# A change to a kernel

A Trainium2 kernel in Tile. Each change is traced through the code before it is run; then its result is given, and at the end why.

## The inputs

From the reference program:

~~~python
D_MODEL = 1024
BATCH = 1
SEQ = 1024
DEPTH = 1
ATT_HEADS = 8
ATT_KV_HEADS = 2
ATT_HEAD_DIM = 64
ATT_GROUP = ATT_HEADS // ATT_KV_HEADS
WINDOW = 128
ATT_BLOCK = 128
RET_HEADS = 4
RET_KEY_DIM = 128
RET_VAL_DIM = 256
RET_CHUNK = 128
D_FF = -(-8 * D_MODEL // (3 * 256)) * 256
EPS = 1e-6
ATT_Q_W = ATT_HEADS * ATT_HEAD_DIM
ATT_KV_W = ATT_KV_HEADS * ATT_HEAD_DIM
RET_QK_W = RET_HEADS * RET_KEY_DIM
RET_V_W = RET_HEADS * RET_VAL_DIM
IN_WIDTHS = (ATT_Q_W, ATT_KV_W, ATT_KV_W, RET_QK_W, RET_QK_W, RET_V_W, RET_V_W, D_MODEL, D_MODEL)
D_IN = sum(IN_WIDTHS)
HEAD_DIM = 64
D_MIX = D_MODEL
D_ATTN = D_MIX // 2
D_SGU = D_MIX - D_ATTN
N_ATTN_HEADS = D_ATTN // HEAD_DIM
N_SGU_GROUPS = D_SGU // HEAD_DIM
SGU_GROUP_DIM = D_SGU // N_SGU_GROUPS
D_IN_PROJ = 3 * D_ATTN + 2 * D_SGU
DILATED_BRANCHES = ((128, 1), (512, 4), (2048, 16))
SGU_CHUNK = 128
D_FF_2 = 4 * D_MODEL
N_REL_BUCKETS = 32
REL_MAX_DISTANCE = 1024
RMS_EPS = 1e-6
LN_EPS = 1e-5
NEG_INF = -1e30
def setup_inputs(seed=0):
    out = dict(first_inputs(seed))
    for name, value in second_inputs(seed + 1).items():
        if name != "x":
            out[name + "_2"] = value
    return out
def setup_inputs(seed=0):
    import zlib
    import numpy as np
    out = dict(_drawn_inputs(seed))
    spreads = {}
    factors = {'norm_mix': 2.763,
     'att_sinks': 28.688,
     'ret_gn_gain': 6.773,
     'norm_ffn': 3.451,
     'sgu_ln_b_2': 5.431}
    for name, (base, spread) in spreads.items():
        noise = np.random.default_rng([zlib.crc32(name.encode()), seed]).standard_normal(out[name].shape)
        drawn = base * np.exp(spread * noise) if base else spread * noise
        out[name] = __import__('jax').numpy.asarray(drawn.astype(out[name].dtype))
    for name, factor in factors.items():
        out[name] = (out[name] * factor).astype(out[name].dtype)
    return out
~~~

## The kernel

This version passes the check below. Parts that the changes do not touch are left out, as marked.

~~~python
from collections import deque
from contextlib import ExitStack
import numpy as np
import concourse.bass as bass
import concourse.tile as tile
from concourse import mybir
from concourse._compat import with_exitstack
F32 = mybir.dt.float32
F32R = mybir.dt.float32r
AF = mybir.ActivationFunctionType
ALU = mybir.AluOpType
PSUM = bass.MemoryType.PSUM
DRAM = bass.MemoryType.DRAM
P = 128
D = 1024
SEQ = 1024
# ... lines 17 to 21 left out
BIG = 3.0e38
# ... lines 23 to 25 left out
L_CLS = 512
L_BAND = 384
L_BIAS = L_CLS + L_BAND
def _constants():
    c = {}
    ident = np.eye(P, dtype=np.float32)
# ... lines 32 to 70 left out
class Act:
# ... lines 72 to 80 left out
    def pair(self, kp, half):
        if (kp, half) not in self.t:
            self.t[(kp, half)] = (
                self.k.S(f"{self.name}h{kp}_{half}", [P, 2, 512], F32R),
                self.k.S(f"{self.name}l{kp}_{half}", [P, 2, 512], F32R),
            )
        return self.t[(kp, half)]
# ... lines 88 to 96 left out
class Rows:
# ... lines 98 to 100 left out
    def turn(self, t):
# ... lines 102 to 104 left out
        z, th, o = self.xn.pop(t), t // 4, (t % 4) * P
# ... lines 106 to 110 left out
        for q in range(2):
            tp = k.PT("tp")
# ... lines 113 to 131 left out
    def half(self, kt, th):
        hi, lo = self.keep[{(0, 0): 1, (1, 0): 2, (0, 1): 8, (1, 1): 4}[kt // 4, th]][kt % 4 // 2]
# ... lines 134 to 139 left out
class Kern:
    NS = 43
    def __init__(self, ctx, tc, a):
        self.tc, self.nc, self.a = tc, tc.nc, a
        self.cp = ctx.enter_context(tc.tile_pool(name="cp", bufs=1))
        self.sp = ctx.enter_context(tc.tile_pool(name="sp", bufs=self.NS))
        self.rp = ctx.enter_context(tc.tile_pool(name="rp", bufs=2))
        self.hp = ctx.enter_context(tc.tile_pool(name="hp", bufs=6))
        self.mp = ctx.enter_context(tc.tile_pool(name="mp", bufs=24))
        self.pm = ctx.enter_context(tc.tile_pool(name="pm", bufs=4, space=PSUM))
        self.pt = ctx.enter_context(tc.tile_pool(name="pt", bufs=3, space=PSUM))
        self.pv = ctx.enter_context(tc.tile_pool(name="pv", bufs=1, space=PSUM))
        self.dp = ctx.enter_context(tc.tile_pool(name="dp", bufs=1, space=DRAM))
        self.n = 0
        self.pend, self.act = deque(), []
        self.parts, self.own_load = {}, {}
# ... lines 156 to 165 left out
    def nm(self, s):
        self.n += 1
        return f"{s}_{self.n}"
    def S(self, name, shape=(P, 1024), dt=F32):
        return self.sp.tile(list(shape), dt, tag="s", name=self.nm(name))
    def H(self, name, shape=(P, 512), dt=F32):
        return self.hp.tile(list(shape), dt, tag="h", name=self.nm(name))
    def M(self, name, n):
        return self.mp.tile([P, 8], F32, tag="m", name=self.nm(name))[:, :n]
# ... lines 175 to 179 left out
        return self.pt.tile([P, 4, P], F32, tag="tp", name=self.nm(name))
    def PV(self, name):
        return self.pv.tile([P, 512], F32, tag="pv", name=self.nm(name))
# ... lines 183 to 188 left out
        for _ in range(self.new if new is None else new):
# ... lines 190 to 207 left out
    def add_piece(self, key, ck, shape, src):
        def emit(r):
            hi = self.S("wh", shape, F32R)
            lo = self.S("wl", shape, F32R)
# ... lines 212 to 218 left out
    def split(self, hi, lo, s, late=False):
# ... lines 220 to 259 left out
        for _ in range(2):
# ... lines 261 to 274 left out
    def t2_chunk(self, wa, ca, wb, cb, keys):
# ... lines 276 to 278 left out
        vb = wb[:, cb : cb + P].rearrange("(k p) c -> p k c", p=P)
# ... lines 280 to 349 left out
    def d_chunks(self, w, k0, m, key, order, cols=(0, 512), n=512, late=False):
# ... lines 351 to 356 left out
        at = {1: (0, 0), 3: (1, 1), 7: (0, 1), 2: (1, 0)}
# ... lines 358 to 372 left out
        def piece(p, j):
            ks = slice(per * j, min(per * j + per, m))
# ... lines 375 to 383 left out
            def emit(r):
# ... lines 385 to 397 left out
                lo = self.S("wl", shape, F32R)
# ... lines 399 to 414 left out
    def s_group(self, ps, w, ops, first):
        nc = self.nc
        hi, lo = w
# ... lines 418 to 421 left out
    def s_run(self, op, pairs, at={}):
# ... lines 423 to 486 left out
    def t_group(self, ps, w, X, half, kts, cs=0):
        nc = self.nc
        hi, lo = w
# ... lines 490 to 505 left out
    def m_group(self, ps, X, t, ws, mid=None):
# ... lines 507 to 520 left out
        nc.gpsimd.tensor_scalar(v, ssq, scale, eps, op0=ALU.mult, op1=ALU.add)
# ... lines 522 to 528 left out
        nc.scalar.activation(xn, xt, AF.Square, accum_out=ssq)
# ... lines 530 to 569 left out
        for k0, m in self.dchunks:
# ... lines 571 to 581 left out
        for k0, m in self.echunks:
            self.d_chunks(a["w_ff2_2"][0], k0, m, f"e{k0}", ORD_M)
    def run(self):
# ... lines 585 to 587 left out
        self.ident = self.cp.tile([P, P], F32, name="ident")
# ... lines 589 to 604 left out
        for step in "10sst111":
# ... lines 606 to 652 left out
    def small_columns(self):
# ... lines 654 to 657 left out
        tp = self.PT("tp")
# ... lines 659 to 662 left out
    def block1(self, X):
# ... lines 664 to 696 left out
        aq = [None] * 4
# ... lines 698 to 722 left out
        ak, avt, av = kv.pop("k"), kv.pop("v"), self.S("av")
        kv.clear()
        def av_tr():
            for h in range(2):
                tp = self.PT("tp")
# ... lines 728 to 773 left out
        for i in range(8):
# ... lines 775 to 777 left out
            for half in range(2):
                sl = slice(512 * half, 512 * half + 512)
                po = self.PM("ao")
# ... lines 781 to 798 left out
        def gate_load():
            if finals:
                i, th = finals.popleft()
                t, sl = self.S("gm", [P, 2, 512]), slice(512 * th, 512 * th + 512)
# ... lines 803 to 830 left out
        def wo_evac(p, s, ps):
            th, ch = self.OUT[p]
            t = 4 * th + s
            sl = res[t][:, 512 * ch : 512 * ch + 512]
# ... lines 835 to 843 left out
    def ffn1(self, X, x1_d):
# ... lines 845 to 871 left out
        def gate_ev(i):
            def ev(th, c, ps, add):
                t = self.S("sg", [P, 2, 512]) if (i + c, 1 - th) not in sg else sg[i + c, 1 - th][1]
                sl = t[:, th, :]
# ... lines 876 to 882 left out
        def up_ev(i):
            def ev(th, c, ps, add):
                sl, t = sg[i + c, th]
# ... lines 886 to 915 left out
        for ci, (k0, m) in enumerate(self.dchunks):
# ... lines 917 to 920 left out
            def evac(p, s, ps):
                th, ch = self.OUT[p]
                t = 4 * th + s
                sl = res[t][:, 512 * ch : 512 * ch + 512]
                nc.vector.tensor_tensor(sl, ps, sl, ALU.add)
                if last:
                    if p == 2 and s == 0:
                        self.pend.append(self.sgu_tables())
                    if p in (2, 4):
                        self.pend.append(self.final_chain(res[t], t, gf, gm, x2_d[t], Z.xn))
# ... lines 931 to 934 left out
            self.d_run(f"d{k0}", k0, m, ORD_M, evac)
        self.block2(Z, x2_d)
    def pieces8(self, key):
        ws = [self.get(f"{key}_{s}") for s in range(4)]
        return [(kt, ws[kt // 2][0][:, kt % 2, :], ws[kt // 2][1][:, kt % 2, :]) for kt in range(8)]
    OUT = {1: (0, 0), 5: (1, 1), 6: (0, 1), 3: (0, 1), 7: (1, 1), 2: (0, 0), 4: (1, 0)}
    def d_queue(self, mid_d, chunks):
        self.mid_d, self.mid_rows, self.a_ready = mid_d, {}, {}
        self.a_todo = deque((c, k0, m, kept, p, j) for c, k0, m, o, kept in chunks for p in o for j in range((m + 1) // 2))
        self.a_rows = deque((k0 + m * kh + 2 * j, min(2, m - 2 * j), th) for c, k0, m, o, kept in chunks
# ... lines 945 to 948 left out
    def a_load(self, n=1):
        for _ in range(n):
# ... lines 951 to 954 left out
    def a_split(self, force=False, s=0):
        if not self.a_todo:
            return
        c, k0, m, kept, p, j = self.a_todo[0]
        if not force and self.a_done - self.a_used >= self.a_ahead - s % 2 * 2:
            return
        q = {(kh, th): (k0 + m * kh + 2 * j, th) for kh in range(2) for th in range(2)}
# ... lines 962 to 970 left out
        hi, lo = self.S("midh", [P, n, 512], F32R), self.S("midl", [P, n, 512], F32R)
# ... lines 972 to 983 left out
        elif p == 6:
            op(y, y, x[0], ALU.subtract)
        elif p == 3:
            op(y, x[0], y, ALU.subtract)
        elif p == 7:
            op(y, x[0], x[1], ALU.subtract)
        self.split(hi, lo, y, late=True)
# ... lines 991 to 993 left out
        self.a_ready[c, p, j] = hi, lo
    def part(self, p, s):
        th, ch = self.OUT[p]
        k = th, ch, s // 2
        if p in (2, 5, 6):
            if k not in self.parts:
                self.parts[k] = self.S("yp", [P, 2, 512])
            return self.parts[k][:, s % 2, :]
        return (self.parts.pop(k) if s % 2 else self.parts[k])[:, s % 2, :]
    def d_first(self):
        self.a_load(2)
        for _ in range(2):
            yield
            yield
            self.a_split(True)
        self.flush()
    def d_run(self, key, c, m, order, evac, feat=False, n=512, keep=None):
# ... lines 1011 to 1014 left out
        for p in order:
# ... lines 1016 to 1023 left out
            W = [self.get(f"{key}:{p}_{j}") for j in range(-(-m // per))]
            if p == 1 or p == order[0]:
                acc[p] = [self.PM("da") for _ in range(n // P if feat else 4)]
            elif p in (5, 2):
                acc[p] = ([self.PT("db").rearrange("p a b -> p (a b)") for _ in range(3)] + [self.PV("db")])[: n // P if feat else 4]
            else:
                acc[p] = acc[5 if p == 3 else 1]
            for s in range(len(acc[p])):
                ps = acc[p][s]
                for kt in range(m):
# ... lines 1034 to 1037 left out
                    nc.tensor.matmul(ps, xh, wh, start=(kt == 0 and p in (1, 5, 2)), stop=False, skip_group_check=True)
                    nc.tensor.matmul(ps, xh, wl, start=False, stop=False, skip_group_check=True)
                    nc.tensor.matmul(ps, xl, wh, start=False, stop=(kt == m - 1), skip_group_check=True)
# ... lines 1041 to 1046 left out
    def final_chain(self, xt, t, gf, gm, x2_d, done):
        nc = self.nc
        xn = self.S("xn")
        ssq = self.M("ssq", 1)
        nc.scalar.activation(xn, xt, AF.Square, accum_out=ssq)
        r = yield from self.rstd(ssq, 1, 1.0 / D, EPS)
        nc.vector.scalar_tensor_tensor(xt, xt, r, gf, op0=ALU.mult, op1=ALU.mult)
        nc.sync.dma_start(x2_d, xt)
        yield
        ssq = self.M("ssq", 1)
        nc.scalar.activation(xn, xt, AF.Square, accum_out=ssq)
        r = yield from self.rstd(ssq, 1, 1.0 / D, EPS)
        nc.vector.scalar_tensor_tensor(xn, xt, r, gm, op0=ALU.mult, op1=ALU.mult)
        done[t] = xn
    def query_operand(self):
        nc = self.nc
        q = {}
        def put(h, ps):
            q[h] = t = self.S("qst", [P, 2, 512], F32R)
            for s in range(2):
                pr = slice(64 * s, 64 * s + 64)
                nc.scalar.copy(t[pr, s, :], ps[pr, :])
            for s in range(2):
# ... lines 1070 to 1102 stand in the diff
        nh = nk // P
# ... lines 1104 to 1110 stand in the diff
            for j in range(2):
                h, x = 4 * s + 2 * u + j, 2 * s + j
                nc.vector.tensor_tensor_reduce(
                    out=z[:, x, :nk], in0=sc[s][:, 256 * j : 256 * j + nk], in1=self.alibi[h][:, c0:], scale=-0.125,
                    scalar=self.nsink[:, h : h + 1], op0=ALU.add, op1=ALU.min, accum_out=nm[:, x : x + 1])
                nc.scalar.activation(z[:, x, :nk], z[:, x, :nk], AF.Exp, bias=nm[:, x : x + 1], scale=-1.0,
                                     accum_out=den[:, x : x + 1])
        sk = self.sink.rearrange("p (s r) -> p s r", s=2)[:, :, 2 * u : 2 * u + 2]
        nc.vector.tensor_tensor(es.rearrange("p (s r) -> p s r", s=2), nm.rearrange("p (s r) -> p s r", s=2), sk, ALU.add)
        nc.scalar.activation(es, es, AF.Exp)
        yield
        nc.vector.tensor_tensor(den, den, es, ALU.add)
        nc.vector.reciprocal(den, den)
        pT = self.S("pT", [P, 8, P])
        for s in range(2):
            tp = self.PT("tp")
            for j in range(2):
                for e in range(nh):
                    nc.tensor.transpose(tp[:, j * nh + e, :], z[:, 2 * s + j, e * P : e * P + P], self.ident)
            dst = pT[:, 2 * nh * s : 2 * nh * (s + 1), :]
            if s == 0:
                nc.scalar.copy(dst, tp[:, : 2 * nh, :])
            else:
                nc.vector.tensor_copy(dst, tp[:, : 2 * nh, :])
        yield
        pv = self.PV("pv")
        for s in range(2):
            for j in range(2):
                x = 2 * s + j
                for e in range(nh):
                    kb = n - nh + 1 + e
                    nc.tensor.matmul(pv[:, 64 * x : 64 * x + 64], pT[:, x * nh + e, :],
                                     av[:, kb * P + 64 * s : kb * P + 64 * s + 64], start=(e == 0), stop=(e == nh - 1))
        at = self.H("at", [P, 2, 2, 64])
        nc.vector.tensor_tensor(
            at.rearrange("p j s d -> p s j d"), pv[:, 0:256].rearrange("p (s j d) -> p s j d", s=2, j=2),
            den.rearrange("p (s j) -> p s j", s=2)[:, :, :, None].to_broadcast([P, 2, 2, 64]), ALU.mult)
        yield
        tp = self.PM("tq").rearrange("p (a b) -> p a b", b=P)
        for j in range(2):
            nc.tensor.transpose(tp[:, j, :], at[:, j].rearrange("p s d -> p (s d)"), self.ident)
        hi, lo = att.pair(u, n // 4)
        att.missing.discard(2 * n + u)
        o = (n % 4) * P
        nc.scalar.copy(hi[:, :, o : o + P], tp[:, 0:2, :])
        nc.vector.tensor_tensor(lo[:, :, o : o + P], tp[:, 0:2, :], hi[:, :, o : o + P].bitcast(F32), ALU.subtract)
    def queue_retention(self, heads, qk, rg_d, rows):
        parts = [self.retention(h, *qk[h], rg_d, rows) for h in heads]
        for gens in zip(*parts):
            self.pend.extend(gens)
    def retention(self, h, qd, kT, rg_d, rows):
# ... lines 1162 to 1166 left out
        def vload():
            for b in range(2):
# ... lines 1169 to 1171 left out
                v.append(t.rearrange("p t c -> p (t c)"))
            yield
        def chunk(c):
            cs = slice(c * P, c * P + P)
            vc = v[c // 4][:, 256 * (c % 4) : 256 * (c % 4) + 256]
            tp = self.PT("tp")
            nc.tensor.matmul(tp[:, 0, :], kT[:, cs], qd[:, cs], start=True, stop=True)
            if c < 7:
                nc.tensor.transpose(tp[:, 1, :], kT[:, cs], self.ident)
            sd = self.H("sd", [P, 2, P])
            nc.vector.tensor_tensor(sd[:, 0, :], tp[:, 0, :], g_dec, ALU.mult)
            if c < 7:
                nc.vector.tensor_scalar(sd[:, 1, :], tp[:, 1, :], self.dk[:, h : h + 1], None, op0=ALU.mult)
            yield
            if c % 4 == 0:
                st["o"][c // 4] = self.S("ro", [P, 4, 256])
            if c == 0:
                st["mv"] = self.mp.tile([P, 8, 2], F32, tag="mv", name=self.nm("mv"), bufs=4)
            ps = self.PS("po")
            po, kv = ps[:, 0:256], ps[:, 256:512]
            nc.tensor.matmul(po, sd[:, 0, :], vc, start=True, stop=(c == 0))
            if c > 0:
                nc.tensor.matmul(po, qd[:, cs], st["S"], start=False, stop=True)
            if c < 7:
                nc.tensor.matmul(kv, sd[:, 1, :], vc, start=True, stop=True)
                new = self.hp.tile([P, 256], F32, tag="st", name=self.nm("st"), bufs=4)
                if c == 0:
                    nc.vector.tensor_copy(new, kv)
                else:
                    nc.vector.scalar_tensor_tensor(new, st["S"], gc, kv, op0=ALU.mult, op1=ALU.add)
                st["S"] = new
            o = st["o"][c // 4][:, c % 4, :]
            nc.scalar.copy(o, po)
            bs = self.M("bs", 6)
# ... lines 1206 to 1208 left out
        def finish():
            yield
            r = yield from self.rstd(st["mv"][:, :, 1], 8, 1.0, EPS)
            sg = [self.S("sgr") for _ in range(2)]
# ... lines 1213 to 1216 left out
            for c in range(8):
                o = st["o"][c // 4][:, c % 4, :]
                nc.vector.tensor_scalar(o, o, st["mv"][:, c, 0:1], r[:, c : c + 1], op0=ALU.subtract, op1=ALU.mult)
                if c % 4 == 3:
                    yield
            for half in range(2):
                for f in range(2):
                    tp = self.PT("tp")
                    for s in range(4):
                        nc.tensor.transpose(tp[:, s, :], st["o"][half][:, s, f * P : f * P + P], self.ident)
                    sl = slice(512 * half, 512 * half + 512)
                    nc.vector.scalar_tensor_tensor(
                        rows[2 * h, half][:, f, :], tp.rearrange("p a b -> p (a b)"), self.gn2[:, 2 * h + f : 2 * h + f + 1],
                        sg[f][:, sl], op0=ALU.mult, op1=ALU.mult)
                    yield
            self.ret_heads -= 1
        return [vload()] + [chunk(c) for c in range(8)] + [finish()]
    def bias_build(self):
# ... lines 1235 to 1242 left out
        for lo, hi in ((0, L_CLS), (L_CLS, L_BIAS)):
            ps = self.PS("bias")
            nc.tensor.matmul(ps[0:8, : hi - lo], rb, oh[:, lo:hi], start=True, stop=True)
            nc.vector.scalar_tensor_tensor(R[:, lo:hi], ps[0:8, : hi - lo], 8.0, rw[:, lo:hi], op0=ALU.mult, op1=ALU.add)
        d1 = dp.tile([8, L_BIAS], F32, name="bias_d1")
        nc.sync.dma_start(d1, R)
        d2 = dp.tile([8, P, L_BIAS], F32, name="bias_d2")
        nc.sync.dma_start(d2, bass.AP(tensor=d1.tensor, offset=d1.offset, ap=[[L_BIAS, 8], [0, P], [1, L_BIAS]]))
        self.bias_d = d2
    def bias_load(self, off, n, name, heads=range(8)):
        d2 = self.bias_d
        per = 1024 // n
        tiles = []
        for h0 in heads[::per]:
            m = per
            t = self.S(name, [P, m, n])
            src = bass.AP(tensor=d2.tensor, offset=d2.offset + h0 * P * L_BIAS + off + 127,
                          ap=[[L_BIAS - 1, P], [P * L_BIAS, m], [1, n]])
            self.nc.sync.dma_start(t, src)
            tiles += [t[:, i, :] for i in range(m)]
        return tiles
    def block2(self, Z, x2_d):
# ... lines 1265 to 1267 left out
        v_d = dp.tile([SEQ, 512], F32, name="v_d")
# ... lines 1269 to 1274 left out
        def vz_evac(p, s, ps):
# ... lines 1276 to 1279 left out
            if p in (2, 5, 6):
                nc.scalar.copy(self.part(p, s), ps)
            elif ch == 0:
                f = self.H("vt")
                if p == 1:
                    nc.vector.tensor_tensor(f, ps, self.part(p, s), ALU.add)
                else:
                    nc.scalar.copy(f, ps)
                nc.sync.dma_start(v_d[t * P : (t + 1) * P, :], f)
            else:
# ... lines 1290 to 1292 left out
                self.pend.append(self.sgu_tile(t, g, wsT, bT, mix_d, left))
# ... lines 1294 to 1298 left out
        def zu_evac(p, s, ps):
# ... lines 1300 to 1310 left out
            if p in (2, 5, 6):
                nc.scalar.copy(self.part(p, s), ps)
# ... lines 1313 to 1315 left out
                nc.vector.tensor_tensor(g, ps, self.part(p, s), ALU.add)
                src = g
            nc.scalar.activation(g, src, AF.Gelu_apprx_tanh)
            mx = mix[ch, th][:, s, :]
            v = mx.rearrange("p (b t) -> p b t", t=P)
            nc.vector.scalar_tensor_tensor(v, v, self.lng[:, i : i + 1], bT[:, i, :].unsqueeze(1).to_broadcast([P, 4, P]),
                                           op0=ALU.mult, op1=ALU.add)
            nc.vector.tensor_tensor(g, g, mx, ALU.mult)
            nc.sync.dma_start(sgu_d[i][:, 512 * th : 512 * th + 512], g)
            if s:
                del mix[ch, th]
# ... lines 1327 to 1341 stand in the diff
            th, ch = self.OUT[p]
            if p in (2, 5, 6):
                nc.scalar.copy(self.part(p, s), ps)
                return
            src = ps
            if p != 4:
                src = self.H("f")
                nc.vector.tensor_tensor(src, ps, self.part(p, s), ALU.add)
# ... lines 1350 to 1366 stand in the diff
        self.d_run("qk", "qk", 4, ORD_V, qk_evac, feat=True, keep=Z.keep)
# ... lines 1368 to 1381 stand in the diff
        sq = self.mp.tile([P, 8, 2], F32, tag="mv", name="msq", bufs=4)
        def wp_group(t, ch, wl):
            if ch == 0:
                ys.append(self.S("y"))
            ps = self.PM("wp")
            self.m_group(ps, MX, t, wl)
            if ch == 0 or t >= 5:
                self.tick()
            sl = ys[t][:, 512 * ch : 512 * ch + 512]
            nc.scalar.activation(self.H("junk"), ps, AF.Square, accum_out=sq[:, t, ch : ch + 1])
            nc.vector.tensor_tensor(sl, ps, gpo[:, 512 * ch : 512 * ch + 512], ALU.mult)
        lead = 13
        gpo = self.bcast("gpo", a["g_post_mix_2"][0])
        self.low = nc.gpsimd
        wl = None
        for u in range(2):
            for n in range(NT):
# ... lines 1399 to 1404 stand in the diff
                    self.ahead += 1
                    self.tick()
                if i >= lead:
                    if i == lead:
                        wl = pieces("wp0")
                    self.ahead = 0
                    wp_group(i - lead, 0, wl)
                if i == 13:
                    self.pend.append(self.sgu_in(1, sgu_d, MX))
        gpf = self.bcast("gpf", a["g_pre_ffn_2"][0])
        x3_d = [dp.tile([P, 1024], F32, name=f"x3_d{t}") for t in range(NT)]
# ... lines 1416 to 1421 left out
        for ch in range(2):
            if ch == 1:
                wl = pieces("wp1")
            for t in range(NT):
                if ch == 0 and t < 2 * NT - lead:
                    continue
                if ch == 1:
                    xt = self.S("x2")
                    nc.sync.dma_start(xt, x2_d[t])
                    xs.append(xt)
# ... lines 1432 to 1436 left out
                if ch == 1:
                    self.pend.append(self.post_chain(ys[t], xs[t], t, sq, gpf, x3_d[t], X3.xn))
# ... lines 1439 to 1443 left out
    def post_chain(self, y, xt, t, sq, gpf, x3_d, done):
        nc = self.nc
        ssq = self.M("ssq", 1)
        nc.vector.tensor_tensor(ssq, sq[:, t, 0:1], sq[:, t, 1:2], ALU.add)
        r = yield from self.rstd(ssq, 1, 1.0 / D, EPS)
        nc.vector.scalar_tensor_tensor(xt, y, r, xt, op0=ALU.mult, op1=ALU.add)
        nc.sync.dma_start(x3_d, xt)
        yield
        ssq = self.M("ssq", 1)
        nc.scalar.activation(y, xt, AF.Square, accum_out=ssq)
        r = yield from self.rstd(ssq, 1, 1.0 / D, EPS)
        nc.vector.scalar_tensor_tensor(y, xt, r, gpf, op0=ALU.mult, op1=ALU.mult)
        done[t] = y
    def ffn2(self, X, x3_d, turned):
# ... lines 1458 to 1468 left out
        def ff_evac(p, s, ps):
# ... lines 1470 to 1472 left out
            if p in (2, 5, 6):
                nc.scalar.copy(self.part(p, s), ps)
# ... lines 1475 to 1481 left out
        self.d_queue(mid_d, [(k0, k0, m, ORD_M, False) for k0, m in self.echunks])
        self.s_run(X.ops, pairs, {
            len(pairs) - 3: lambda: self.pend.append(self.d_first()),
# ... lines 1485 to 1488 left out
        ys = [self.S("y2") for _ in range(NT)]
        for ci, (k0, m) in enumerate(self.echunks):
# ... lines 1491 to 1494 left out
            def evac(p, s, ps):
                th, ch = self.OUT[p]
                t = 4 * th + s
                sl = ys[t][:, 512 * ch : 512 * ch + 512]
                if ci == 0 and p in (ORD_M[0], 5, 6, 4):
                    nc.scalar.copy(sl, ps)
                else:
                    nc.vector.tensor_tensor(sl, ps, sl, ALU.add)
                if p in (7, 4) and not last:
                    self.a_load()
                if last and p in (3, 7):
                    xs[t] = self.S("x3")
                    nc.sync.dma_start(xs[t], x3_d[t])
                    sq[t] = q = self.M("osq", 2)
                    nc.scalar.activation(self.H("junk"), sl, AF.Square, accum_out=q[:, 0:1])
                    nc.gpsimd.tensor_scalar(q[:, 0:1], q[:, 0:1], 1.0 / D, EPS, op0=ALU.mult, op1=ALU.add)
                    yg[t] = self.S("yg")
                    nc.gpsimd.tensor_tensor(yg[t][:, 512 * ch : 512 * ch + 512], sl, gpo[:, 512 * ch : 512 * ch + 512], ALU.mult)
                if last and p in (2, 4):
                    nc.scalar.activation(self.H("junk"), sl, AF.Square, accum_out=sq[t][:, 1:2])
                    nc.vector.tensor_tensor(yg[t][:, 512 * ch : 512 * ch + 512], sl, gpo[:, 512 * ch : 512 * ch + 512], ALU.mult)
                    self.pend.append(self.out_chain(yg.pop(t), xs.pop(t), t, sq[t]))
            self.d_run(f"e{k0}", k0, m, ORD_M, evac)
        self.drain()
    def out_chain(self, yg, xt, t, sq):
        nc = self.nc
        r = yield from self.rstd(sq[:, 1:2], 1, 1.0 / D, sq[:, 0:1])
        for ch in range(2):
            sl = slice(512 * ch, 512 * ch + 512)
            if ch == 1 and t < 6:
                nc.scalar.activation(yg[:, sl], yg[:, sl], AF.Copy, scale=r)
                nc.gpsimd.tensor_tensor(yg[:, sl], yg[:, sl], xt[:, sl], ALU.add)
            else:
                nc.vector.scalar_tensor_tensor(yg[:, sl], yg[:, sl], r, xt[:, sl], op0=ALU.mult, op1=ALU.add)
            nc.sync.dma_start(self.a["out"][0][t * P : (t + 1) * P, sl], yg[:, sl])
    def sgu_tables(self):
# ... lines 1531 to 1539 left out
        yield
        for q in range(2):
            tp = self.PT("tp")
            for s in range(4):
                nc.tensor.transpose(tp[:, s, :], wsr[:, 4 * q + s, :], self.ident)
            nc.vector.tensor_copy(wsT[:, 4 * q : 4 * q + 4, :], tp)
            yield
        ps = self.PT("sgu")
        for g in range(8):
            nc.tensor.matmul(ps[64 * (g % 2) : 64 * (g % 2) + 64, g // 2, :], ones, wsT[:, g, :], start=True, stop=True)
        for k in range(4):
            nc.vector.scalar_tensor_tensor(bT[:, k, :], ps[:, k, :], self.lnb[:, k : k + 1], bT[:, k, :],
                                           op0=ALU.mult, op1=ALU.add)
    def sgu_tile(self, t, z, wsT, bT, mix_d, left):
        nc = self.nc
        bs, mv = self.M("bs", 6), self.M("mv", 2)
        nc.vector.bn_stats(bs, z)
        nc.vector.bn_aggr(mv, bs)
        r = yield from self.rstd(mv[:, 1:2], 1, 1.0, LN_EPS)
        yield
        nc.vector.tensor_scalar(z, z, mv[:, 0:1], r, op0=ALU.subtract, op1=ALU.mult)
        yield
        yield
        yield
        ps = self.PT("sgu")
        for g in range(8):
            pr = slice(64 * (g % 2), 64 * (g % 2) + 64)
            nc.tensor.matmul(ps[pr, g // 2, :], z[:, 64 * g : 64 * g + 64], wsT[:, g, :], start=True, stop=True)
        m = self.H("mx", [P, 4, P])
        nc.scalar.copy(m, ps)
        nc.sync.dma_start(mix_d[:, :, t * P : t * P + P].rearrange("k p t -> p k t"), m)
        left[0] -= 1
    def sgu_in(self, half, sgu_d, MX):
# ... lines 1573 to 1576 left out
        nxt = load(0)
        yield
        for i in range(4):
            r, nxt = nxt, (load(i + 1) if i < 3 else None)
            yield
            hi, lo = MX.pair(2 + i // 2, half)
            self.flush()
            self.split(hi[:, i % 2, :], lo[:, i % 2, :], r, late=True)
        self.flush()
        MX.missing -= {("s", 4 * half + t) for t in range(4)}
    def dil_quad(self, kind, where, u, qs, ks, vt, bias, cls_d, MX=None):
# ... lines 1588 to 1619 stand in the diff
            tp = self.PT("tp")
# ... lines 1621 to 1627 stand in the diff
                    nc.vector.tensor_copy(pT[:, 4:8, :], tp)
            else:
                for e, (o, w, _) in enumerate(segs):
                    src = tp.rearrange("p (x e) q -> p x e q", e=2)[0:w, :, e, :]
                    dst = pT[:, 4 * g : 4 * g + 4, :].rearrange("p (x e) q -> p x e q", e=2)[0:w, :, e, :]
                    if g == 0:
                        nc.scalar.copy(dst, src)
                    else:
                        nc.vector.tensor_copy(dst, src)
# ... lines 1637 to 1671 stand in the diff
            MX.missing.discard(n)
@with_exitstack
def kernel_body(ctx: ExitStack, tc: tile.TileContext, args: dict):
    with tc.manual_schedule():
        Kern(ctx, tc, args).run()
_INS = ['x', 'norm_mix', 'w_in', 'att_sinks', 'ret_gn_gain', 'w_att_o', 'w_ret_o', 'w_out', 'norm_ffn', 'w_gate',
        'w_up', 'w_down', 'final_norm', 'g_pre_mix_2', 'w_in_2', 'sgu_ln_g_2', 'sgu_ln_b_2', 'sgu_w_2', 'sgu_b_2',
        'w_out_2', 'g_post_mix_2', 'g_pre_ffn_2', 'w_ff1_2', 'w_ff2_2', 'g_post_ffn_2', 'rel_bias_2']
_OUT = (1, 1024, 1024)
def kernel(**inputs):
    import concourse.bacc as _bacc
# ... lines 1683 to 1687 left out
    for name, arr in data.items():
        arrays[f"in_{name}_dram"] = arr
        args[name] = nc.dram_tensor(f"in_{name}_dram", arr.shape, mybir.dt.from_np(arr.dtype), kind="ExternalInput").ap()
    args["out"] = nc.dram_tensor("out_0_dram", _OUT, F32, kind="ExternalOutput").ap()
# ... lines 1692 to 1695 left out
~~~

## The check

Each version is built for the chip and then run in the instruction-level simulator with its race detector on. The run must end, and the outputs must be finite and agree with the reference within bounds. A version can fail by a data race, a semaphore race, a deadlock, NaN or inf, wrong values, a read of memory that it has not written, or a refusal by the build. The simulator fills memory that was never written with NaN and refuses most reads of bytes that still belong to an earlier tile. Tile gives a tile its slot at its first write; tiles of one tag take their slots in the order in which the code first writes them, while other ready work may be reordered; a deadlock over slots is found when the kernel is built.

## Change 1, to the kernel above

~~~diff
--- before.py
+++ after.py
@@ -1070,33 +1070,34 @@
                 pr, po = slice(64 * s, 64 * s + 64), slice(64 - 64 * s, 128 - 64 * s)
                 nc.vector.tensor_tensor(t[po, s, :], ps[pr, :], t[pr, s, :].bitcast(F32), ALU.subtract)
         return q, put
-    def key_operand(self):
+    def key_operand(self, r=1):
         nc = self.nc
         k = [self.S("kst", dt=F32R) for _ in range(3)]
         def put(h, ps):
-            sl = slice(512 * h, 512 * h + 512)
+            w = 512 // r
+            v = [x.rearrange("p (r j) -> p r j", r=r)[:, :, w * h : w * h + w] for x in k]
+            ps = ps.rearrange("p (j r) -> p r j", r=r)
             for s in range(2):
                 pr = slice(64 * s, 64 * s + 64)
-                nc.scalar.copy(k[s][pr, sl], ps[pr, :])
+                nc.scalar.copy(v[s][pr], ps[pr])
             for s in range(2):
                 pr, po = slice(64 * s, 64 * s + 64), slice(64 - 64 * s, 128 - 64 * s)
-                nc.vector.tensor_tensor(k[2][pr, sl], ps[pr, :], k[s][pr, sl].bitcast(F32), ALU.subtract)
-                nc.scalar.copy(k[s][po, sl], ps[pr, :])
+                nc.vector.tensor_tensor(v[2][pr], ps[pr], v[s][pr].bitcast(F32), ALU.subtract)
+                nc.scalar.copy(v[s][po], ps[pr])
         return k, put
-    def scores(self, sc, qs, ks, q0, k0, step, nk):
-        nc = self.nc
-        qc = slice(q0 % 512, q0 % 512 + step * (P - 1) + 1, step)
-        kc = slice(k0, k0 + step * (nk - 1) + 1, step)
-        th = q0 // 512
+    def scores(self, sc, qs, ks, q, keys):
+        nc = self.nc
         for j in range(2):
             for s in range(2):
-                nc.tensor.matmul(sc[s][:, 256 * j : 256 * j + nk], qs[j][th][:, s, qc], ks[j][s][:, kc],
-                                 start=(j == 0), stop=False, skip_group_check=True)
+                for i, (o, n, f) in enumerate(keys):
+                    nc.tensor.matmul(sc[s][:, 256 * j + o : 256 * j + o + n], q(qs[j])[:, s], f(ks[j][s]),
+                                     start=(j == i == 0), stop=False, skip_group_check=True)
         for j in range(2):
-            for s in range(2):
-                pr = slice(64 * s, 64 * s + 64)
-                nc.tensor.matmul(sc[s][:, 256 * j : 256 * j + nk], qs[j][th][pr, s, qc], ks[j][2][pr, kc],
-                                 start=False, stop=(j == 1), skip_group_check=True)
+            for i, (o, n, f) in enumerate(keys):
+                for s in range(2):
+                    pr = slice(64 * s, 64 * s + 64)
+                    nc.tensor.matmul(sc[s][:, 256 * j + o : 256 * j + o + n], q(qs[j])[pr, s], f(ks[j][2])[pr],
+                                     start=False, stop=(j == 1 and i == len(keys) - 1), skip_group_check=True)
     def att1_quad(self, n, u, aq, ak, av, att):
         nc = self.nc
         nk = P if n == 0 else 2 * P
@@ -1104,7 +1105,9 @@
         k0 = max(0, (n - 1) * P)
         c0 = 2 * P - nk
         sc = [self.PS("sc") for _ in range(2)]
-        self.scores(sc, aq[2 * u : 2 * u + 2], [ak, ak], n * P, k0, 1, nk)
+        qo = n * P % 512
+        self.scores(sc, aq[2 * u : 2 * u + 2], [ak, ak], lambda t: t[n * P // 512][:, :, qo : qo + P],
+                    [(0, nk, lambda t: t[:, k0 : k0 + nk])])
         z = self.S("z", [P, 4, 256])
         nm, den, es = self.M("nm", 4), self.M("den", 4), self.M("es", 4)
         for s in range(2):
@@ -1327,15 +1330,29 @@
         self.ahead = 3
         self.d_run("zu", "zu", 4, ORD_V, zu_evac, feat=True, n=256, keep=Z.keep)
         vsrc = v_d.rearrange("(j r) c -> r j c", r=4)
-        def vc_load(c):
-            t = self.S("vc", [P, 2, 512])
-            nc.sync.dma_start(t, vsrc[c].rearrange("(b p) c -> p b c", p=P))
-            vc.append(t)
-        vc, cb = [], []
+        def v_slot(name, vs, u, i):
+            if i % 3 == 0:
+                t = self.S(name, [P, 3, 260])
+                nc.vector.memset(t.rearrange("p s (h d) -> p (s h) d", d=65)[:, :, 64:65], 1.0)
+                for k in range(3):
+                    vs[u, i + k] = t[:, k, :]
+            return vs[u, i].rearrange("p (h d) -> p h d", d=65)[:, :, 0:64]
+        def vc_load(u, i):
+            c, b = divmod(i, 2)
+            v = v_slot("vc", vc, u, i)
+            nc.sync.dma_start(
+                v, vsrc[c, P * b : P * b + P, 256 * u : 256 * u + 256].rearrange("p (h d) -> p h d", d=64))
+        def vb_load(u, m):
+            lo, hi = max(0, 32 * m - 16), min(256, 32 * m + 16)
+            v, w = v_slot("vb", vb, u, m), hi - lo
+            for c in range(4):
+                nc.sync.dma_start(
+                    v[c * w : c * w + w], vsrc[c, lo:hi, 256 * u : 256 * u + 256].rearrange("p (h d) -> p h d", d=64))
+        vc, vb, cb = {}, {}, []
         cls_d = dp.tile([SEQ, 2, 264], F32, name="cls_d")
         qs, ks, kput = [None] * 4, [None] * 4, [None] * 4
-        qput = [None] * 4
-        cls = [self.dil_quad("c", (c, qb), u, qs, ks, vc, cb, cls_d)
+        qput, qc = [None] * 4, [None] * 4
+        cls = [self.dil_quad("c", (c, qb), u, qc, ks, vc, cb, cls_d)
                for u in range(2) for qb in range(2) for c in range(4)]
         self.cap = next(i for i, p in enumerate(self.pieces) if p[0].startswith("wp0"))
         def qk_evac(p, s, ps):
@@ -1350,17 +1367,23 @@
             if ch == 0:
                 if p == 1:
                     qs[s], qput[s] = self.query_operand()
+                    qc[s] = {}
                 qput[s](th, src)
+                qc[s][th] = t = self.S("qc", [P, 2, 512], F32R)
+                for i in range(2):
+                    nc.gpsimd.tensor_copy(t[:, i, :].rearrange("p (r j) -> p r j", r=4),
+                                          qs[s][th][:, i, :].rearrange("p (j r) -> p r j", r=4))
             else:
                 if p == 3:
-                    ks[s], kput[s] = self.key_operand()
+                    ks[s], kput[s] = self.key_operand(4)
                 kput[s](th, src)
             if p == 7 and s == 0:
-                vc_load(0)
+                for i in range(3):
+                    vc_load(0, i)
                 cb.extend(self.bias_load(0, 384, "cb", range(4)))
             if p == 4 and s == 0:
-                for c in range(1, 4):
-                    vc_load(c)
+                for i in range(3, 8):
+                    vc_load(0, i)
             if p == 4 and s == 3:
                 self.pend.extend(cls)
         self.ahead = 3
@@ -1368,14 +1391,20 @@
         Z.keep.clear()
         self.ahead, self.cap = 0, 10 ** 9
         cb += self.bias_load(0, 384, "cb", range(4, 8))
+        for i in range(8):
+            vc_load(1, i)
         MX = MixAct(self, "mx", 8)
         MX.expect(range(NT))
         MX.expect(("s", t) for t in range(NT))
-        vb = [self.S("vb", [P, 2, 512]) for _ in range(5)]
         for m in range(9):
-            lo, hi = max(0, P * m - 64), min(SEQ, P * m + 64)
-            nc.sync.dma_start(vb[m // 2][0 : hi - lo, m % 2, :], v_d[lo:hi, :])
-        bb = self.bias_load(L_CLS, 256, "bb")
+            vb_load(0, m)
+        bb = []
+        for h in range(0, 8, 4):
+            b, t = self.bias_load(L_CLS, 256, "bn", range(h, h + 4)), self.S("bb", [P, 4, 256])
+            for i in range(4):
+                nc.gpsimd.tensor_copy(t[:, i, :].rearrange("p (g r j) -> p g r j", g=2, r=4),
+                                      b[i].rearrange("p (g j r) -> p g r j", g=2, r=4))
+                bb.append(t[:, i, :])
         while self.pend:
             self.pump()
         ys = []
@@ -1399,6 +1428,9 @@
                 self.pend.append(self.dil_quad("b", n, u, qs, ks, vb, bb, cls_d, MX))
                 self.pump()
                 i = NT * u + n
+                if i == 4:
+                    for m in range(9):
+                        vb_load(1, m)
                 if i == 7:
                     self.pend.append(self.sgu_in(0, sgu_d, MX))
                 if i in (5, 7, 9, 11):
@@ -1588,32 +1620,51 @@
         nc = self.nc
         if kind == "c":
             c, qb = where
-            q0, k0, step, nk, b0 = c + 512 * qb, c, 4, 256, 128 - 128 * qb
-            segs = [(0, P, vt[c][:, 0, :]), (P, P, vt[c][:, 1, :])]
+            q = lambda t: t[qb][:, :, P * c : P * c + P]
+            keys = [(0, 256, lambda t: t[:, 256 * c : 256 * c + 256])]
+            segs = [(e * P, P, vt[u, 2 * c + e]) for e in range(2)]
+            parts = [(0, 256, lambda b: b[:, 128 - 128 * qb : 384 - 128 * qb], lambda z: z)]
             co = self.H("co", [P, 264])
         else:
             n = where
-            lo, hi = max(0, P * n - 64), min(SEQ, P * n + 192)
-            q0, k0, step, nk, b0 = n * P, lo, 1, hi - lo, lo - (P * n - 64)
-            segs = []
-            for m in (n, n + 1):
-                a0, a1 = max(0, P * m - 64), min(SEQ, P * m + 64)
-                segs.append((a0 - lo, a1 - a0, vt[m // 2][0 : a1 - a0, m % 2, :]))
             x2 = self.S("xc", [P, 2, 264])
             nc.sync.dma_start(x2[:, 0, :], cls_d[n * P : n * P + P, u, :])
+            yield
             co = x2[:, 1, :]
+            q0 = P * (n % 4)
+            q = lambda t: t[n // 4][:, :, q0 : q0 + P]
+            k0, cut, k1 = max(0, 32 * n - 16), 32 * n + 16, min(256, 32 * n + 48)
+            segs = [(0, 4 * (cut - k0), vt[u, n]), (4 * (cut - k0), 4 * (k1 - cut), vt[u, n + 1])]
+            by_class = lambda t: t.rearrange("p (r j) -> p r j", r=4)
+            if k1 - k0 == 64:
+                keys = [(0, 256, lambda t: by_class(t)[:, :, k0:k1].rearrange("p r (g j) -> p g r j", g=2))]
+                parts = [(0, 256, lambda b: b, lambda t: t)]
+            else:
+                keys = [(o, w, lambda t, lo=k0 + o // 4, w=w: by_class(t)[:, :, lo : lo + w // 4]) for o, w, _ in segs]
+                parts = [(o, w, lambda b, e=e, at=(k0 + o // 4 + 16 - 32 * n) % 32, w=w:
+                          by_class(b[:, P * e : P * e + P])[:, :, at : at + w // 4], by_class)
+                         for e, (o, w, _) in enumerate(segs)]
         sc = [self.PS("sc") for _ in range(2)]
-        self.scores(sc, qs[2 * u : 2 * u + 2], ks[2 * u : 2 * u + 2], q0, k0, step, nk)
+        self.scores(sc, qs[2 * u : 2 * u + 2], ks[2 * u : 2 * u + 2], q, keys)
         z = self.S("z", [P, 4, 256])
+        nk = sum(w for _, w, _ in segs)
         for s in range(2):
             for j in range(2):
                 h, x = 4 * u + 2 * j + s, 2 * j + s
-                nmc = co[:, 256 + x : 257 + x]
-                nc.vector.tensor_tensor_reduce(
-                    out=z[:, x, :nk], in0=sc[s][:, 256 * j : 256 * j + nk], in1=bias[h][:, b0 : b0 + nk], scale=-0.125,
-                    scalar=BIG, op0=ALU.add, op1=ALU.min, accum_out=nmc)
-                nc.scalar.activation(z[:, x, :nk], z[:, x, :nk], AF.Exp, bias=nmc, scale=-1.0,
-                                     accum_out=co[:, 260 + x : 261 + x])
+                nm = co[:, 260 + x : 261 + x]
+                least = BIG if kind == "c" else x2[:, 0, 260 + x : 261 + x]
+                for o, w, fb, fz in parts:
+                    nc.vector.tensor_tensor_reduce(
+                        out=fz(z[:, x, o : o + w]), in0=fz(sc[s][:, 256 * j + o : 256 * j + o + w]), in1=fb(bias[h]),
+                        scale=-0.125, scalar=least, op0=ALU.add, op1=ALU.min, accum_out=nm)
+                    least = nm
+                nc.scalar.activation(z[:, x, :nk], z[:, x, :nk], AF.Exp, bias=nm, scale=-1.0)
+        if kind == "b":
+            d = self.M("d", 4)
+            nc.gpsimd.tensor_tensor(d, co[:, 260:264], x2[:, 0, 260:264], ALU.subtract)
+            nc.scalar.activation(d, d, AF.Exp)
+            v = x2[:, 0, 0:260].rearrange("p (h d) -> p h d", d=65)
+            nc.gpsimd.tensor_tensor(v, v, d[:, :, None].to_broadcast([P, 4, 65]), ALU.mult)
         yield
         pT = self.S("pT", [P, 8, P])
         for g in range(2):
@@ -1621,7 +1672,7 @@
             for x in range(2):
                 for e, (o, w, _) in enumerate(segs):
                     nc.tensor.transpose(tp[0:w, 2 * x + e, :], z[:, 2 * g + x, o : o + w], self.ident)
-            if kind == "c" or segs[0][1] == segs[1][1]:
+            if segs[0][1] == segs[1][1]:
                 if g == 0:
                     nc.scalar.copy(pT[:, 0:4, :], tp)
                 else:
@@ -1637,35 +1688,26 @@
         yield
         pv = self.PV("pv")
         for x in range(4):
-            h = 4 * u + x
             for e, (o, w, vv) in enumerate(segs):
-                nc.tensor.matmul(pv[:, 64 * x : 64 * x + 64], pT[0:w, 2 * x + e, :], vv[:, 64 * h : 64 * h + 64],
+                nc.tensor.matmul(pv[:, 65 * x : 65 * x + 65], pT[0:w, 2 * x + e, :], vv[0:w, 65 * x : 65 * x + 65],
                                  start=(e == 0), stop=(e == 1))
-        nc.vector.tensor_copy(co[:, 0:256], pv[:, 0:256])
         if kind == "c":
+            nc.scalar.copy(co[:, 0:260], pv[:, 0:260])
             nc.sync.dma_start(cls_d.rearrange("(j r) u c -> r j u c", r=4)[c, P * qb : P * qb + P, u, :], co)
             return
-        d, e = (self.mp.tile([P, 2, 4], F32, tag="d2", name=self.nm("d2"), bufs=6) for _ in range(2))
-        mn, rc = self.M("mn", 4), self.M("rc", 4)
-        nc.vector.tensor_tensor(mn, x2[:, 0, 256:260], x2[:, 1, 256:260], ALU.min)
-        nc.vector.tensor_tensor(d, mn[:, None, :].to_broadcast([P, 2, 4]), x2[:, :, 256:260], ALU.subtract)
-        nc.scalar.activation(e, d, AF.Exp)
-        yield
-        nc.vector.tensor_tensor(d, e, x2[:, :, 260:264], ALU.mult)
-        nc.vector.tensor_tensor(rc, d[:, 0, :], d[:, 1, :], ALU.add)
-        nc.vector.reciprocal(rc, rc)
-        nc.gpsimd.tensor_tensor(e, e, rc[:, None, :].to_broadcast([P, 2, 4]), ALU.mult)
-        for i in range(2):
-            v = x2[:, i, 0:256].rearrange("p (h d) -> p h d", d=64)
-            nc.gpsimd.tensor_tensor(v, v, e[:, i, :, None].to_broadcast([P, 4, 64]), ALU.mult)
-        nc.gpsimd.tensor_tensor(co[:, 0:256], co[:, 0:256], x2[:, 0, 0:256], ALU.add)
-        yield
+        nc.vector.tensor_tensor(co[:, 0:260], pv[:, 0:260], x2[:, 0, 0:260], ALU.add)
+        sums = co[:, 0:260].rearrange("p (h d) -> p h d", d=65)
+        rc = self.M("rc", 4)
+        nc.vector.reciprocal(rc, sums[:, :, 64])
+        y = x2[:, 0, 0:256]
+        nc.gpsimd.tensor_tensor(y.rearrange("p (h d) -> p h d", d=64), sums[:, :, 0:64],
+                                rc[:, :, None].to_broadcast([P, 4, 64]), ALU.mult)
         yield
         yield
         tp = self.PM("tq").rearrange("p (a b) -> p a b", b=P)
         for j in range(2):
-            nc.tensor.transpose(tp[:, j, :], co[:, P * j : P * j + P], self.ident)
-        hi, lo = (z[:, :, (n % 4) * P : (n % 4) * P + P] for z in MX.pair(u, n // 4))
+            nc.tensor.transpose(tp[:, j, :], y[:, P * j : P * j + P], self.ident)
+        hi, lo = (z[:, :, q0 : q0 + P] for z in MX.pair(u, n // 4))
         nc.scalar.copy(hi, tp[:, 0:2, :])
         nc.vector.tensor_tensor(lo, tp[:, 0:2, :], hi.bitcast(F32), ALU.subtract)
         if u == 1:
~~~

### Trace

1. The diff, hunk by hunk.
- `key_operand(r=1)`: three `kst` tiles (tag `s`), optionally in class order; `ps` is viewed as `p r j`.
- `scores`: operands come from callables and a list `keys`; start/stop flags change on `sc[0]`, `sc[1]`.
- `att1_quad`: passes the new arguments.
- V loads: `v_slot` packs three blocks of 260 columns per `s` tile, with a ones column; `vc_load(u, i)` and `vb_load(u, m)` replace the old loads.
- `qk_evac`: eight new `qc` tiles (tag `s`), copied on GpSimd; `key_operand(4)`; moved V loads.
- After `d_run("qk")`: `vc_load(1, i)`, `vb_load(0, m)`, `bn` staging tiles and `bb` tiles. Later, `vb_load(1, m)` at `i == 4`.
- `dil_quad`: class-ordered keys, chained minimum, sums from column 64 of each 65, new merge; tag `d2` goes away.

2. `key_operand(4)`. `w = 512 // 4 = 128`. The destination view is 4 classes by 256, sliced at 128h. `ps` as `p (j r) -> p r j` is [.,4,128], so position 4j+r of half h lands at column 256r + 128h + j. With r=1 the view is [P,1,512] at 512h, as before. Shapes agree on every copy and on the subtract. Closed.

3. `scores`. Could a second `start` clear a partial sum? `start=(j == i == 0)` is true once per bank, and the two values of `s` use different tiles. Later column ranges find clear bits and overwrite; the Trainium skill's PSUM page describes exactly that behaviour for a bank whose first matmul alone clears. The low-part products accumulate on columns already written. The 64-row products with s=0 go only to `sc[0]`, and those with s=1 only to `sc[1]`. In `att1_quad`, n=5 gives `t[1][:, :, 128:256]`, the same queries as before. Closed.

4. Class queries. For half th, `qc[s][th]` holds class r at column 128r + j. `t[qb][:, :, P * c : P * c + P]` therefore picks queries 512qb + 4j + c. Keys 256c..256c+255 are class c. The V row block is `vt[u, 2 * c + e]`, and `divmod(i, 2)` fills it from class c, block e. Agreement holds. The generators slice `qc` only when they run, and it is filled at p=1 and p=4 before `self.pend.extend(cls)`.

5. Band keys.
- n=0: k0=0, cut=16, k1=48. Segments are (0,64) and (64,128). Bias `at` is 16 with width 16, then 0 with width 32.
- n=3: k0=80, cut=112, k1=144. There are 64 positions per class and one 4-D view ordered g, r, j. `bb` has the same order from `p (g j r) -> p g r j`.
- n=7: k0=208, cut=240, k1=256. Segments are (0,128) and (128,64). `at` is 0, then 32 % 32 = 0 with width 16.

`vb_load` m=0 has w=16 and fills rows 0:64; m=4 fills 0:128; m=8 fills 0:64. Each row order is class then j, matching its segment. Values close.

6. Ones columns and the merge. `memset(...[:, :, 64:65], 1.0)` covers all 128 rows of 3 blocks by 4 heads; 3*260 = 780 fits in 1024 columns. `pv` uses 260 of 512 columns. For the band, `least` starts at the class minimum; `d = nm - nm_class`, and exp(d) rescales both the sums and the values in one 65-wide multiply. The edge tiles chain `least = nm` into the second reduce. The result divides by `sums[:, :, 64]`. GpSimd touches only `co`, `x2`, `d`, `rc` and `y`, all in SBUF. The arithmetic closes.

7. Are vt keys present when read? `cls` is appended at p=4, s=3, after blocks 0 to 7 of u=0. The u=1 generators need bias entries 4 to 7, loaded only after `d_run` in both versions, so they cannot have run inside it. `vc_load(1, i)` sits beside that load. No missing name.

8. Slots of tag `s`: `NS = 43`, unchanged. Is there room once `d_run("qk")` has ended? Tiles with readers still to come, in first-write order:
- `qst`: 4 pairs by 2 halves = 8. The band reads them.
- `qc`: 4 by 2 = 8. The class generators read them.
- `kst`: 4 by 3 = 12.
- `vc` u=0: i = 0, 3, 6 = 3 tiles.
- `cb`: 1024 // 384 = 2 heads per tile, so 2 + 2 = 4.
- `vc` u=1: 3 tiles.
- `vb` u=0: m = 0, 3, 6 = 3 tiles.

The sum is 8 + 8 + 12 + 3 + 4 + 3 + 3 = 41. The old version at this point had 8 + 12 + 4 + 4 + 5 = 33, plus 2 `bb` tiles = 35, leaving 8 slots for `z` and `pT`.

9. The `bn`/`bb` loop by hand.
- h=0: `bn` is written by its DMA, slot 42. `bb` is written by the GpSimd copy, slot 43.
- h=4: `bn` can reuse the first `bn` slot once its four copies end. The total is 43 again. `bb` then makes its first write while this `bn` is the source of that very copy. It needs a 44th slot.

10. Could one of the 41 be released earlier? `qc`, `vc` u=0 and the first `cb` tiles are released only after the class generators of u=0. Those are appended at the last `s` of p=4. That product comes last; it writes the second query half, with the keys from p=3 and p=7 already in place for `cls`. The pumping loop `while self.pend: self.pump()` stands after the `bb` loop. Each class generator needs `z` and `pT`, tag `s`, and the first writes that this loop pumps come after `bb`'s in code order. Lines 1041 to 1046 of `d_run` are left out; a tick there could advance a generator or so, but freeing a `qc` pair or a `vc` tile takes several complete generators, and all u=1 ones remain impossible there.

11. Would the deadlock vanish if the second `bb` did get a slot? Persistent tiles would be 41 + 2 = 43, with none left for the `z` and `pT` that the class generators have still to write, and only their work frees any of these. The shortage therefore does not hinge on the staging tile. Any `MX.pair` or prefetched weight tile would only add to it.

12. Other places. `vb_load(1, m)` at i=4 comes after `vc`, `cb` and `qc` are dead: 8 + 12 + 3 + 3 + 2 = 28 before work tiles, which is no comparable squeeze. Removing `d2` frees space only.

13. Weighing: layouts, flags and the merge hold. The slot count fails on every schedule: the second `bb` first write waits for a slot whose release depends on class work queued behind it in the same tag. The forecast is a slot deadlock found at build time.

Verdict before the run: it deadlocks (chance of passing: 6 in 100).

### Result

The version deadlocked.

~~~text
DeadlockException: Deadlock detected!
Tile bb_2371_13279 (needed by I-13280, InstTensorCopy from kernel.py::1405) is waiting for a slot of tag 's' of pool 'sp' (bufs=43); all of that tag's slots are held by bb_2369_13272, bn_2370_13277, cb_2341_13036, cb_2342_13038, cb_2360_13210, cb_2361_13212, kst_2321_12926, kst_2322_12927, kst_2323_12928, kst_2326_12953, kst_2327_12954, kst_2328_12955, kst_2330_12976, kst_2331_12977, kst_2332_12978, kst_2334_12999, kst_2335_13000, kst_2336_13001, qc_2289_12700, qc_2292_12725, qc_2295_12747, qc_2298_12769, qc_2347_13118, qc_2351_13147, qc_2353_13167, qc_2355_13187, qst_2288_12695, qst_2291_1272 [cut]
If the tiles on a line above must be live at the same time, raise bufs= for their tag or give some of them another tag.
  line 1734, in kernel: with tile.TileContext(nc) as tc:
~~~

## Trying a fix

Steps 8 to 11 found this fault: `bb_2371` needs a slot of tag `s` (`bufs=43`) while one `bb`, one `bn`, `cb`, `qc` and the others hold it. A repair must free `qc`, `cb` and `vc` before `vb` and `bb` are written, and leave room for `z`.

~~~diff
--- before.py
+++ after.py
@@ -1386,12 +1386,17 @@
                     vc_load(0, i)
             if p == 4 and s == 3:
-                self.pend.extend(cls)
+                self.pend.extend(cls[:8])
         self.ahead = 3
         self.d_run("qk", "qk", 4, ORD_V, qk_evac, feat=True, keep=Z.keep)
         Z.keep.clear()
         self.ahead, self.cap = 0, 10 ** 9
+        while self.pend:
+            self.pump()
         cb += self.bias_load(0, 384, "cb", range(4, 8))
         for i in range(8):
             vc_load(1, i)
+        self.pend.extend(cls[8:])
+        while self.pend:
+            self.pump()
         MX = MixAct(self, "mx", 8)
         MX.expect(range(NT))
~~~

The first drain holds 8 + 8 + 12 + 3 + 2 = 33 lasting tiles, so 10 slots serve `z` and `pT`; the second holds at most 32 once the u=0 `qc` and `cb` tiles are dead. `vb`, `bn` and `bb` then follow near 30. The generators keep their order. The left-out pump may leave a few unfinished, which the margin should absorb. What remains is a squeeze at `vb_load(1, m)`, beside likely prefetched weights, or a value fault that the deadlock hid. Chance of passing: 77 in 100.

The patched version passed the check.

The run confirms that the patched order builds and passes; it was not run on a chip. This cures the overlap of lifetimes, with `NS = 43` unchanged. It gives up having the u=1 `vc` and `cb` loads ahead of the u=0 class work, and the `vb` and `bn` loads ahead of all the class work. "must free `qc`, `cb` and `vc`" is too strong: the u=0 share is enough by count. The forecast's "near 30" can be checked by step 8's method: `qst`, `kst`, `vb`, `bb` and one `bn` make 8 + 12 + 3 + 2 + 1 = 26, before the tiles of the class generators that the left-out `pump` leaves unfinished. The forecast guessed at the left-out `pump`.

## Why change 1 failed

A tile takes its slot at its first write, in code order within its tag; the check's own terms say so. A slot that only later first writes of the same tag can free therefore never comes. Before the change the same point held 33 lasting tiles plus 2 `bb`, by step 8's count. That left 8 slots for `z` and `pT`, so the class generators could run after the `bb` load.

On a chip. The build stops while the instructions are being ordered, so no program exists and nothing reaches a chip.

The trace in hindsight. Steps 8 and 9 decided it: 41 tiles, then `bb` and `bn` to 43, then a second `bb` as the 44th.

Step 10 leaned on the left-out end of `d_run`, where a tick might have freed class tiles. The message settles this: all 8 `qc` and all 4 `cb` are still held. Step 11, a shortage for `z` even if the second `bb` had its slot, agrees with 41 + 2 = 43 but was not run.

The patched version avoids it by pumping the class work before `vb` and `bb` are loaded, and the squeeze that step 12 weighed at `vb_load(1, m)` did not stop it. The failed build computed no values, so it left the layout, flag and merge results of steps 2 to 6 untested; the patched version keeps those lines and passes.

To carry over. When a change adds long-lived tiles to a shared tag, count the live tiles at each preload, including a staging tile together with its destination. Where the generators that release slots make their own first writes later in that same tag, check that enough slots stay free for those writes after the preload.
